# A change to a kernel

A Trainium2 kernel in Tile for eight cores. Each change is traced through the code before it is run; then its result is given, and at the end why.

## The inputs

From the reference program:

~~~python
D_MODEL = 2048
BATCH = 1
SEQ = 512
DEPTH = 1
D_MIX = D_MODEL
D_CONV = D_MIX // 2
CONV_WIDTH = 3
N_HEADS = 8
HEAD_DIM = 128
D_ATTN = N_HEADS * HEAD_DIM
N_KV_HEADS = 2
GQA_GROUP = N_HEADS // N_KV_HEADS
D_KV = N_KV_HEADS * HEAD_DIM
N_BRANCH = 3
CMP_LEN = 32
CMP_STRIDE = 16
CMP_HIDDEN = 256
SLC_LEN = 64
N_SLC = 16
WINDOW = 512
Q_BLOCK = 128
ROPE_THETA = 10000.0
D_FF = 4 * D_MODEL
EPS = 1e-6
FORCE_BONUS = 1e4
D_IN = 3 * D_CONV + D_ATTN + 2 * N_BRANCH * D_KV + N_BRANCH * N_HEADS
kernel_name = "hybrid_shortconv_nsa_adaln_block"
_drawn_inputs = setup_float32
def setup_float32(seed: int = 0) -> dict:
    key = jax.random.key(0)
    ks = jax.random.split(key, 24)
    f32 = jnp.float32
    def nrm(k, shape, s):
        return jax.random.normal(k, shape, f32) * s
    L = DEPTH
    return {
        "x": nrm(ks[0], (BATCH, SEQ, D_MODEL), 1.0),
        "c": nrm(ks[1], (BATCH, D_MODEL), 1.0),
        "w_ada": nrm(ks[2], (L, D_MODEL, 6 * D_MODEL), 0.5 * D_MODEL ** -0.5),
        "b_ada": nrm(ks[3], (L, 6 * D_MODEL), 0.02),
        "norm1_g": 1.0 + nrm(ks[4], (L, D_MODEL), 0.02),
        "w_in": nrm(ks[5], (L, D_MODEL, D_IN), D_MODEL ** -0.5),
        "conv_w": nrm(ks[6], (L, CONV_WIDTH, D_CONV), CONV_WIDTH ** -0.5),
        "conv_b": nrm(ks[7], (L, D_CONV), 0.02),
        "cmp_pe_k": nrm(ks[8], (L, CMP_LEN, HEAD_DIM), 0.1),
        "cmp_pe_v": nrm(ks[9], (L, CMP_LEN, HEAD_DIM), 0.1),
        "cmp_w1_k": nrm(ks[10], (L, CMP_LEN * HEAD_DIM, CMP_HIDDEN), (CMP_LEN * HEAD_DIM) ** -0.5),
        "cmp_w2_k": nrm(ks[11], (L, CMP_HIDDEN, HEAD_DIM), CMP_HIDDEN ** -0.5),
        "cmp_w1_v": nrm(ks[12], (L, CMP_LEN * HEAD_DIM, CMP_HIDDEN), (CMP_LEN * HEAD_DIM) ** -0.5),
        "cmp_w2_v": nrm(ks[13], (L, CMP_HIDDEN, HEAD_DIM), CMP_HIDDEN ** -0.5),
        "gnorm_conv_g": 1.0 + nrm(ks[14], (L, D_CONV), 0.02),
        "gnorm_attn_g": 1.0 + nrm(ks[15], (L, D_ATTN), 0.02),
        "w_out": nrm(ks[16], (L, D_MIX, D_MODEL), D_MIX ** -0.5),
        "norm2_g": 1.0 + nrm(ks[17], (L, D_MODEL), 0.02),
        "w_ff1": nrm(ks[18], (L, D_MODEL, D_FF), D_MODEL ** -0.5),
        "w_ff2": nrm(ks[19], (L, D_FF, D_MODEL), D_FF ** -0.5),
        "normf_g": 1.0 + nrm(ks[20], (D_MODEL,), 0.02),
    }
def setup_float32(seed=0):
    import zlib
    import numpy as np
    out = dict(_drawn_inputs(seed))
    spreads = {}
    factors = {'norm1_g': 7.133,
     'conv_b': 191.53,
     'cmp_pe_k': 8.0,
     'cmp_pe_v': 13.234,
     'gnorm_conv_g': 112.316,
     'gnorm_attn_g': 109.901,
     'norm2_g': 18.091,
     'normf_g': 24.011}
    for name, (base, spread) in spreads.items():
        noise = np.random.default_rng([zlib.crc32(name.encode()), seed]).standard_normal(out[name].shape)
        drawn = base * np.exp(spread * noise) if base else spread * noise
        out[name] = __import__('jax').numpy.asarray(drawn.astype(out[name].dtype))
    for name, factor in factors.items():
        out[name] = (out[name] * factor).astype(out[name].dtype)
    return out
def setup_inputs():
    return {k: jnp.asarray(v).astype(jnp.bfloat16) for k, v in setup_float32(0).items()}
~~~

## The kernel

This version passes the check below. Parts that the changes do not touch are left out, as marked.

~~~python
import numpy as np
import ml_dtypes
import concourse.bass as bass
from concourse import mybir
BF = mybir.dt.bfloat16
F32 = mybir.dt.float32
FP = mybir.dt.float16
ALU = mybir.AluOpType
ACT = mybir.ActivationFunctionType
AX = mybir.AxisListType
EPS = 1e-6
ALL = [list(range(8))]
EIGHT = ("core_a", "core_b", "hbm")
def input_shard_spec():
    return {
        "norm1_g": (None, EIGHT),
        "norm2_g": (None, EIGHT),
        "conv_w": (None, None, EIGHT),
        "conv_b": (None, EIGHT),
        "gnorm_conv_g": (None, EIGHT),
        "gnorm_attn_g": (None, EIGHT),
        "normf_g": (EIGHT,),
# ... lines 23 to 47 left out
def kernel(tc, ins, outs):
    nc = tc.nc
    V, S, G, P, SP = nc.vector, nc.scalar, nc.gpsimd, nc.tensor, nc.sync
    out = outs[0]
    ET = mybir.EngineType
# ... lines 53 to 65 left out
    def spd(after=None, **kw):
        d = SP.dma_start(**kw)
        prev = after or (last[-1] if last else None)
        if prev is not None:
            tc.add_manual_dep(
                d.ins, prev.ins.name,
                mybir.DependencyInfo(mybir.DependencyClass.NoSync, mybir.DependencyReason.SCHED_ONLY),
                reason="issue order",
            )
        last.append(d)
        return d
    def wload(o, i, depth=3):
        ins_ = spd(out=o, in_=i)
        if len(chain) >= depth:
            tc.add_manual_dep(
                ins_.ins,
                chain[-depth].ins.name,
                mybir.DependencyInfo(mybir.DependencyClass.Sync, mybir.DependencyReason.DATA),
                reason="dma depth",
            )
        chain.append(ins_)
        return ins_
    def hold(load, until):
        tc.add_manual_dep(
            load.ins, until.ins.name,
            mybir.DependencyInfo(mybir.DependencyClass.Sync, mybir.DependencyReason.DATA),
            reason="exchange first",
        )
    pending = []
    def fill(ns):
        t = 0
        while pending and t < ns:
            try:
                t += next(pending[0])
            except StopIteration:
                pending.pop(0)
    def drain(gen):
        if gen in pending:
            while pending[0] is not gen:
                fill(1)
            while pending and pending[0] is gen:
                fill(1)
# ... lines 108 to 111 left out
    ):
        def ps(tag, shape, dt=F32):
            n = {"mm": 2, "s": 3, "t": 2, "o": 1}[tag]
            return PS.tile(shape, dt, tag=tag, bufs=n, name="ps_" + tag)
        ident = K.tile([128, 128], BF, name="ident")
        idf = K.tile([128, 128], F32, name="idf")
        cc = K.tile([128, 2], F32, name="cc")
        mhalf = K.tile([128, 4], F32, name="mhalf")
        ones = K.tile([128, 1], BF, name="ones")
        wff1 = K.tile([128, 16, 1024], BF, name="wff1")
        vec = K.tile([128, 40], F32, name="vec")
        xo = K.tile([128, 4, 256], BF, name="xo")
        g12 = K.tile([128, 2, 256], BF, name="g12")
        nfB = K.tile([128, 256], F32, name="nfB")
        m2 = K.tile([128, 4], F32, name="m2")
        e1 = K.tile([128, 8, 4], F32, name="e1")
        hb = K.tile([128, 4 * 8 * 259], BF, name="hb")
        hT = hb[:, 0:8192].bitcast(FP).rearrange("p (k t) -> p k t", k=16)
        h2T = hb[:].rearrange("p (c r f) -> p c r f", c=4, r=8)
        h2p = [K.tile([128, 259], BF, name=f"h2p{c}") for c in range(4)]
        x1b = [K.tile([128, 256], BF, name=f"x1b{c}") for c in range(4)]
        g2c = K.tile([128, 2], FP, name="g2c")
        sc = K.tile([128, 16], FP, name="sc")
        jk2 = K.tile([128, 256], BF, name="jk2")
# ... lines 136 to 138 left out
            V.memset(h2p[c][:, 128:258:129], 0.0)
        def rsq(o, ss, scale, tmp, eng=V):
            eng.tensor_scalar(out=tmp, in0=ss, scalar1=scale, scalar2=EPS, op0=ALU.mult, op1=ALU.add)
            G.tensor_tensor(out=o, in0=tmp, in1=mhalf[:, 0 : o.shape[-1]], op=ALU.pow)
        with tc.sbuf_pool(name="early", bufs=1) as E, tc.sbuf_pool(name="wk", bufs=2) as W:
            tab = E.tile([128, 1280], FP, name="tab")
            msk = E.tile([128, 256], BF, name="msk")
            cosT, sinT = tab[:, 0:512], tab[:, 512:1024]
            rotM, identF = tab[:, 1024:1152], tab[:, 1152:1280]
            causal = msk[:, 0:128]
            cmpb = msk[:, 128:256].rearrange("p (c n) -> p c n", c=4)
            ycA = E.tile([128, 8, 516], BF, name="ycA")
            yaA = [E.tile([128, 8, 129], BF, name=f"yaA{c}") for c in range(4)]
            wgA = E.tile([128, 8, 48], BF, name="wgA")
            kvA = E.tile([128, 8, 512], FP, name="kvA")
            hidA = E.tile([128, 8, 62], F32, name="hidA")
            xnA = E.tile([128, 4, 8, 256], FP, tag="b16", bufs=2, name="xnA")
            ctx1 = tc.collective(
                replica_groups=ALL,
                shared_outs=[xnA[:], e1[:], wgA[:], kvA[:], hidA[:], ycA[:]]
                + [t[:] for t in yaA] + [hb[:]],
                sems=17,
            )
            cc1 = ctx1.__enter__()
            sem = list(cc1.sems)
            def ag(o, i, pat="R p f -> S p R f", a2a=False):
                s = sem.pop(0)
                kw = dict(rearrange=pat) if a2a else dict(repeat=pat)
                inc = cc1.remote_dma_broadcast_einops(o, i, remote_sem=s, **kw)
                cc1.wait_inc(s, inc, acquire=[o])
            crow = E.tile([16, 128], BF, name="crow")
            rows1 = E.tile([14, 128], BF, name="rows1")
            rowsP = E.tile([16, 128], BF, name="rowsP")
            rows3 = E.tile([10, 128], BF, name="rows3")
            ada1 = E.tile([128, 16, 2, 256], BF, tag="b16", bufs=2, name="ada")
            xs = E.tile([128, 2, 512], BF, name="xs")
            xnS = E.tile([128, 2, 512], FP, name="xnS")
            pairF = E.tile([128, 128], F32, name="pairF")
            asrc = ins["w_ada"][0, :, :].rearrange("(k p) (j m) -> p k j m", p=128, j=6)
            S.dma_start(out=tab[:], in_=d_tab[:, :])
            S.dma_start(out=ident[:], in_=d_msk[:, 256:384])
            S.dma_start(out=crow[:], in_=ins["c"][0, :].rearrange("(k p) -> k p", p=128))
            warm = E.tile([128, 4], F32, name="warm")
            S.activation(warm[:], mhalf[:], ACT.Tanh)
            S.dma_start(out=rows1[12:14, :], in_=ins["norm1_g"][0, :].rearrange("(k p) -> k p", p=128))
            bsrc = ins["b_ada"][0, :].rearrange("(j s h m) -> h s j m", j=6, s=8, h=2)
            for h in range(2):
                S.dma_start(out=rows1[6 * h : 6 * h + 6, :], in_=bsrc[h, bass.ds(pidA, 1), :, :])
            f1src = ins["w_ff1"][0, :, :].rearrange("(k p) n -> p k n", p=128)
            wff1_ = []
            def f1load(mp, depth, khs=(0, 1)):
                for kh in khs:
                    wff1_.append(wload(
                        wff1[:, 8 * kh : 8 * kh + 8, 256 * mp : 256 * mp + 256],
                        f1src[:, 8 * kh : 8 * kh + 8, 256 * mp : 256 * mp + 256],
                        depth=depth,
                    ))
            pidS = SP.partition_id()
            for h in range(2):
                spd(
                    out=xs[64 * h : 64 * h + 64, :, :],
                    in_=ins["x"][0, bass.ds(pidS * 64, 64), :].rearrange("t (q h c) -> h t q c", q=2, h=2)[h],
                )
            def ada_load(t, js):
                ls_ = []
                for kh in range(2):
                    for n, j in js:
                        w_ = wload(
                            t[:, 8 * kh : 8 * kh + 8, n, :],
                            asrc[:, 8 * kh : 8 * kh + 8, j, bass.ds(pidS * 256, 256)],
                        )
                        ls_.append(w_)
                return ls_
            ada_load(ada1, [(0, 0), (1, 1)])
            wgp = E.tile([128, 2, 24], BF, name="wgp")
            spd(
                out=wgp[:],
                in_=ins["w_in"][0, bass.ds(pidS * 256, 256), 5632:5656].rearrange("(h p) n -> p h n", p=128),
            )
            wsrc = ins["w_in"][0, :, :].rearrange("(k p) n -> p k n", p=128)
            wkv = E.tile([128, 16, 256], BF, tag="w8", bufs=2, name="wkv")
            fsel = pidS // 2 + pidS // 5 + pidS // 7
            wkv_ = []
            for kh in range(2):
                wkv_ += [None]
                wkv_[kh] = wload(wkv[:, 8 * kh : 8 * kh + 8, :], wsrc[:, 8 * kh : 8 * kh + 8, bass.ds(4096 + fsel * 256, 256)])
            spd(out=cc[:], in_=d_cc[bass.ds(pidS, 1), :, :].rearrange("o p f -> (o p) f"))
            wqc = [E.tile([128, 16, 128], BF, tag="wqc", bufs=4, name=f"wqc{n}") for n in range(4)]
            wq_ = wload(wqc[0][:], wsrc[:, :, bass.ds(3072 + pidS * 128, 128)])
            isk = (pidS // 2) % 2 == 0
            isv = (pidS // 2) % 2 == 1
            cond_a = {}
            def needs(inst, key):
                for d in cond_a[key]:
                    tc.add_manual_dep(
                        inst.ins, d.ins.name,
                        mybir.DependencyInfo(mybir.DependencyClass.Sync, mybir.DependencyReason.DATA),
                        reason="loaded under a condition",
                    )
            def either(key, out_, k_, v_):
                a_ = spd(out=out_, in_=k_, cond=isk)
                b_ = spd(after=last[-2], out=out_, in_=v_, cond=isv)
                cond_a.setdefault(key, []).append(a_)
                tc.declare_no_dep(b_.ins, a_.ins, reason="only one of the two runs")
            spd(out=msk[:], in_=d_msk[:, 0:256])
            either("pe", rowsP[:], ins["cmp_pe_k"][0, :, :], ins["cmp_pe_v"][0, :, :])
            cw1 = E.tile([128, 16, 256], BF, tag="w8", bufs=2, name="cw1")
            for kh in range(2):
                either(
                    "cw1",
                    cw1[:, 8 * kh : 8 * kh + 8, :],
                    *[
                        ins[nm][0, :, :].rearrange("(l p) n -> p l n", p=128)[:, 8 * kh : 8 * kh + 8, :]
                        for nm in ("cmp_w1_k", "cmp_w1_v")
                    ],
                )
            wb_ = []
            for n, off in ((1, 1024), (2, 2048)):
                for kh in range(2):
                    wb_.append(wload(
                        wqc[n][:, 8 * kh : 8 * kh + 8, :],
                        wsrc[:, 8 * kh : 8 * kh + 8, bass.ds(off + pidS * 128, 128)],
                    ))
            spd(out=rows3[0:2, :], in_=ins["norm2_g"][0, :].rearrange("(k p) -> k p", p=128))
            spd(out=rows3[2:5, :], in_=ins["conv_w"][0, :, :])
            spd(out=rows3[5:6, :], in_=ins["conv_b"][:, :])
            spd(out=rows3[6:7, :], in_=ins["gnorm_conv_g"][:, :])
            spd(out=rows3[7:8, :], in_=ins["gnorm_attn_g"][:, :])
            spd(out=rows3[8:10, :], in_=ins["normf_g"][:].rearrange("(k p) -> k p", p=128))
            for kh in range(2):
                wload(wqc[3][:, 8 * kh : 8 * kh + 8, :], wsrc[:, 8 * kh : 8 * kh + 8, bass.ds(pidS * 128, 128)])
            cw2 = E.tile([128, 2, 2, 128], BF, name="cw2")
            for n, nm in enumerate(("cmp_w2_k", "cmp_w2_v")):
                spd(out=cw2[:, n, :, :], in_=ins[nm][0, :, :].rearrange("(t p) n -> p t n", p=128))
            ada2 = E.tile([128, 16, 1, 256], BF, tag="b16", bufs=2, name="ada2")
            ada_load(ada2, [(0, 2)])
            wout = E.tile([128, 16, 256], BF, tag="w8", bufs=2, name="wout")
            wosrc = ins["w_out"][0, :, :].rearrange("(k p) n -> p k n", p=128)
            for kh in (1, 0):
                wload(wout[:, 8 * kh : 8 * kh + 8, :], wosrc[:, 8 * kh : 8 * kh + 8, :])
            spd(
                out=xo[:], in_=ins["x"][0, :, bass.ds(pidS * 256, 256)].rearrange("(c p) m -> p c m", p=128)
            )
            ada3 = E.tile([128, 16, 2, 256], BF, tag="b16", bufs=2, name="ada3")
            ada_load(ada3, [(0, 3), (1, 4)])
            f1load(0, 2)
            f1load(1, 4)
            f1load(2, 6)
            f1load(3, 6)
            def b_of(j):
                return vec[:, j : j + 7 : 6]
# ... lines 290 to 296 left out
                                pg[:, 2 * (n - ns[0]) + h, :],
                                lhsT=lhs(kt, n, h),
                                rhs=sc[:, kt : kt + 1].to_broadcast([128, w]),
                                start=(kt == 0 and n == ns[0] and h == 0),
                                stop=(kt == 15 and n == ns[-1] and h == 1),
                            )
                            yield 33
            def steps(g, n=1000):
                for _ in range(n):
                    if next(g, None) is None:
                        return
            jk = E.tile([128, 2, 512], BF, tag="jkz", name="jk")
            sab = E.tile([128, 2], F32, name="sab")
            rr = E.tile([128, 1], F32, name="rr")
            tmp1 = E.tile([128, 1], F32, name="tmp1")
            V.memset(pairF[:], 0.0)
            for a in range(2):
                for b in range(2):
                    V.tensor_copy(pairF[64 * a : 64 * a + 64, 64 * b : 64 * b + 64], ident[64 * a : 64 * a + 64, 64 * a : 64 * a + 64])
            def modulate(kt):
                R, h = kt // 2, kt % 2
                j = (kt % 4) * 64
                src = xnA[:, kt // 4, :, j : j + 64]
                dst = hT[:, kt, :].rearrange("p (r t) -> p r t", r=8)
                if kt % 4 == 3:
                    return S.activation(
                        dst, src, ACT.Identity, bias=e1[:, R, 2 + h : 3 + h], scale=e1[:, R, h : h + 1]
                    )
                else:
                    return V.tensor_scalar(
                        out=dst, in0=src, scalar1=e1[:, R, h : h + 1],
                        scalar2=e1[:, R, 2 + h : 3 + h], op0=ALU.mult, op1=ALU.add,
                    )
            pc = ps("t", [128, 16], BF)
            P.transpose(pc[:], crow[:], ident[0:16, 0:16])
            cT = E.tile([128, 16], F32, name="cT")
            V.tensor_copy(cT[:], pc[:])
            th = E.tile([128, 16], F32, name="th")
            S.activation(th[:], cT[:], ACT.Tanh, scale=0.5)
            V.tensor_scalar(out=th[:], in0=th[:], scalar1=0.5, scalar2=0.5, op0=ALU.mult, op1=ALU.add)
            V.tensor_tensor(out=sc[:], in0=th[:], in1=cT[:], op=ALU.mult)
            S.activation(jk[:, 0, :], xs[:, 0, :], ACT.Square, accum_out=sab[:, 0:1])
            V.scalar_tensor_tensor(
                out=jk[:, 1, :], in0=xs[:, 1, :], scalar=1.0, in1=xs[:, 1, :],
                op0=ALU.mult, op1=ALU.mult, accum_out=sab[:, 1:2],
            )
            pss = ps("t", [128, 1])
            for n in range(2):
                P.matmul(pss[:], lhsT=pairF[:], rhs=sab[:, n : n + 1], start=(n == 0), stop=(n == 1))
            rsq(rr[:], pss[:], 1.0 / 2048, tmp1[:])
            dg = E.tile([128, 128], FP, name="dg")
            V.tensor_scalar(out=dg[:], in0=ident[:], scalar1=rr[:], scalar2=None, op0=ALU.mult)
            for q in range(2):
                pt = ps("mm", [128, 4, 128])
                for k in range(4):
                    P.matmul(
                        pt[:, k, :], lhsT=xs[:, q, k * 128 : (k + 1) * 128], rhs=dg[:], start=True, stop=True
                    )
                cp = (S.copy, V.tensor_copy)[q](
                    xnS[:, q, :].rearrange("p (h k t) -> p k h t", h=2, k=4),
                    pt[:].rearrange("p k (h t) -> p k h t", h=2),
                )
                if q == 0:
                    hold(wkv_[0], cp)
            def xpiece(g):
                ag(xnA[:, g, :, :], xnS[:, g // 2, 256 * (g % 2) : 256 * (g % 2) + 256])
            xpiece(0)
            pv = ps("t", [128, 14], BF)
            P.transpose(pv[:], rows1[:], ident[0:14, 0:14])
            V.tensor_copy(vec[:, 0:14], pv[:])
            pg = ps("t", [128, 4, 1])
            e1p = E.tile([128, 4], F32, name="e1p")
            t1 = E.tile([128, 2], F32, name="t1")
            ge1 = gemv(ada1, pg)
            steps(ge1, 32)
            steps(ge1)
            V.tensor_tensor(out=e1p[:, 2:4], in0=pg[:, 0:2, 0], in1=b_of(0), op=ALU.add)
            V.tensor_tensor(out=t1[:], in0=pg[:, 2:4, 0], in1=b_of(1), op=ALU.add)
            e1done = V.scalar_tensor_tensor(
                out=e1p[:, 0:2], in0=t1[:], scalar=1.0, in1=vec[:, 12:14], op0=ALU.add, op1=ALU.mult
            )
            hold(wkv_[1], e1done)
            ag(e1[:], e1p[:])
            xpiece(1)
            V.tensor_copy(idf[:], ident[:])
            pwm = ps("o", [128, 512])
            for _ in range(7):
# ... lines 384 to 388 left out
            for kt in range(1, 16):
                md = modulate(kt)
                if kt == 2:
                    hold(wq_, md)
            ag(wgA[:], wgp[:].rearrange("p h n -> p (h n)"))
            ckv = E.tile([128, 512], FP, tag="c1", name="ckv")
            skv = E.tile([128, 512], FP, tag="c2", name="skv")
            V.tensor_scalar(out=ckv[:], in0=cosT, scalar1=cc[:, 0:1], scalar2=cc[:, 1:2], op0=ALU.mult, op1=ALU.add)
            V.tensor_scalar(out=skv[:], in0=sinT, scalar1=cc[:, 0:1], scalar2=None, op0=ALU.mult)
            def projg(w, pm, k0=0, k1=16):
                for kt in range(k0, k1):
                    P.matmul(pm[:], lhsT=w(kt), rhs=hT[:, kt, :], start=(kt == 0), stop=(kt == 15))
                    yield 263
            def rope1(pm, scale):
                u = W.tile([128, 512], FP, name="u")
                S.activation(u[:], pm[:], ACT.Copy, scale=scale)
                return u
            def rope2(u, co, si, dst):
                pr = ps("t", [128, 512])
                P.matmul(pr[:], lhsT=rotM, rhs=u[:], start=True, stop=True)
                a = W.tile([128, 512], FP, bufs=1, name="ra")
                b = W.tile([128, 512], FP, bufs=1, name="rb")
                V.tensor_tensor(out=a[:], in0=u[:], in1=co, op=ALU.mult)
                V.tensor_tensor(out=b[:], in0=pr[:], in1=si, op=ALU.mult)
                return V.tensor_tensor(out=dst, in0=a[:], in1=b[:], op=ALU.add)
            kvS = E.tile([128, 8, 512], FP, name="kvS")
            pm0 = ps("mm", [128, 512])
# ... lines 416 to 432 left out
            wg = E.tile([128, 16, 3], BF, name="wg")
            V.tensor_copy(wg[:], wgA[:].rearrange("p r (h n) -> p (r h) n", h=2)[:, :, bass.ds(pidV * 3, 3)])
            ag(kvA[:], kvS[:], "R p S f -> S p R f", a2a=True)
            steps(gq)
            uq = rope1(pmq, 128.0 ** -0.5)
            Gt = E.tile([128, 2, 2, 32], FP, name="Gt")
            G.memset(Gt[:], 0.0)
            kvc = E.tile([128, 3, 512], FP, name="kvc")
            V.memset(kvc[:, 2, :], 0.0)
            for g in range(2):
                kvdone = V.tensor_copy(kvc[:, g, 0:496], kvS[:, 4 * g, bass.ds((pidV % 2) * 16, 496)])
            hold(wb_[2], kvdone)
            pv2 = ps("t", [128, 16], BF)
            needs(P.transpose(pv2[:], rowsP[:], ident[0:16, 0:16]), "pe")
            V.tensor_copy(kvc[:, 2, 0:16], pv2[:])
            def vec2():
                pv3 = ps("t", [128, 10], BF)
                P.transpose(pv3[:], rows3[:], ident[0:10, 0:10])
                V.tensor_copy(vec[:, 14:24], pv3[:])
            pgt = ps("o", [128, 4, 3])
            for c in range(4):
                for kt in range(16):
                    P.matmul(
                        pgt[:, c, :], lhsT=hT[:, kt, c * 128 : (c + 1) * 128], rhs=wg[:, kt, :],
                        start=(kt == 0), stop=(kt == 15),
                    )
            qT = E.tile([128, 512], FP, name="qT")
            rope2(uq, cosT, sinT, qT[:])
            gate = E.tile([128, 4, 3], F32, name="gate")
            S.activation(gate[:], pgt[:], ACT.Tanh, scale=0.5)
            V.tensor_scalar(out=gate[:], in0=gate[:], scalar1=0.5, scalar2=0.5, op0=ALU.mult, op1=ALU.add)
            vm = E.tile([128, 1], F32, name="vm")
            V.tensor_scalar(out=vm[:], in0=cmpb[:, 0, 0:1], scalar1=0.0, scalar2=None, op0=ALU.is_ge)
            V.tensor_tensor(out=gate[:, 0, 0:1], in0=gate[:, 0, 0:1], in1=vm[:], op=ALU.mult)
            hidS = E.tile([128, 8, 62], F32, name="hidS")
            phs = []
            for t in range(2):
                ph = ps("s", [128, 93])
                for l in range(16):
                    mm = P.matmul(
                        ph[:].rearrange("p (g j) -> p g j", g=3),
                        lhsT=cw1[:, l, t * 128 : (t + 1) * 128], rhs=kvc[:, :, l : l + 481 : 16],
                        start=(l == 0), stop=(l == 15),
                    )
                    if t == 0 and l == 0:
                        needs(mm, "cw1")
                phs.append(ph)
                pec = E.tile([128, 1], F32, name=f"pec{t}")
                V.tensor_copy(pec[:], ph[:, 62:63])
                for g in range(2):
                    V.tensor_scalar(
                        out=hidS[:, 4 * g : 4 * g + 4, 31 * t : 31 * t + 31],
                        in0=ph[:, 31 * g : 31 * g + 31].unsqueeze(1).to_broadcast([128, 4, 31]),
                        scalar1=pec[:], scalar2=None, op0=ALU.add,
                    )
            ag(hidA[:], hidS[:], "R p S f -> S p R f", a2a=True)
            ycp = E.tile([128, 516], BF, name="ycp")
            cv = {}
            def conv():
                pm = ps("mm", [128, 512])
                yield from projg(lambda kt: wqc[1][:, kt, :], pm)
                cv["uc"] = E.tile([128, 512], BF, tag="c1", name="ucs")
                S.copy(cv["uc"][:], pm[:])
                pm = ps("mm", [128, 512])
                yield from projg(lambda kt: wqc[2][:, kt, :], pm)
                cv["h"] = pm
                pm = ps("mm", [128, 512])
                yield from projg(lambda kt: wqc[3][:, kt, :], pm)
                cv["b"] = pm
            def conv1():
                vpad = E.tile([128, 514], BF, tag="c2", name="vpad")
                G.memset(vpad[:, 0:2], 0.0)
                V.tensor_tensor(out=vpad[:, 2:514], in0=cv["h"][:], in1=cv["uc"][:], op=ALU.mult)
                z = E.tile([128, 512], F32, tag="jkz", name="z")
                S.activation(z[:], vpad[:, 2:514], ACT.Identity, bias=vec[:, 19:20], scale=vec[:, 18:19])
                cv["z"], cv["v"] = z, vpad
            def conv2():
                z, vpad = cv["z"], cv["v"]
                for k in (1, 0):
                    V.scalar_tensor_tensor(
                        out=z[:], in0=vpad[:, k : k + 512], scalar=vec[:, 16 + k : 17 + k], in1=z[:],
                        op0=ALU.mult, op1=ALU.add,
                    )
            def conv3():
                z = cv["z"]
                V.tensor_tensor(out=z[:], in0=cv["b"][:], in1=z[:], op=ALU.mult)
                ysq = E.tile([128, 512], BF, tag="c1", name="ysq")
                S.activation(ysq[:], z[:], ACT.Square)
                V.tensor_scalar(out=ycp[:, 0:512], in0=z[:], scalar1=vec[:, 20:21], scalar2=None, op0=ALU.mult)
                conv.ysq = ysq
            def conv_end():
                pq = ps("t", [128, 4])
                for c in range(4):
                    P.matmul(
                        pq[:, c : c + 1], lhsT=conv.ysq[:, c * 128 : (c + 1) * 128], rhs=ones[:],
                        start=True, stop=True,
                    )
                V.tensor_copy(ycp[:, 512:516], pq[:])
                ag(ycA[:], ycp[:])
            gcol = E.tile([128, 6], FP, name="gcol")
            def mod_g(n, tag):
                pg = ps(tag, [128, 2, 32])
                yield from gemv(ada2, pg, (n,))
                V.tensor_tensor(
                    out=gcol[:, 2 * n : 2 * n + 2], in0=pg[:, :, 0], in1=b_of(2 if n == 0 else 5), op=ALU.add
                )
            def bcast(n, dst, tag="t"):
                pb = ps(tag, [128, 256])
                for h in range(2):
                    P.matmul(
                        pb[:, h * 128 : (h + 1) * 128],
                        lhsT=gcol[:, 2 * n + h : 2 * n + h + 1].to_broadcast([128, 128]), rhs=identF,
                        start=True, stop=True,
                    )
                S.copy(dst, pb[:])
            def fold1(kh):
                V.tensor_tensor(
                    out=wout[:, 4 * kh : 4 * kh + 4, :], in0=wout[:, 4 * kh : 4 * kh + 4, :],
                    in1=g12[:, 0:1, :].to_broadcast([128, 4, 256]), op=ALU.mult,
                )
            def mod_n2():
                pg = ps("s", [128, 4, 32])
                yield from gemv(ada3, pg)
                V.tensor_tensor(out=m2[:, 2:4], in0=pg[:, 0:2, 0], in1=b_of(3), op=ALU.add)
                t2 = E.tile([128, 2], F32, name="t2")
                V.tensor_tensor(out=t2[:], in0=pg[:, 2:4, 0], in1=b_of(4), op=ALU.add)
                V.scalar_tensor_tensor(
                    out=m2[:, 0:2], in0=t2[:], scalar=1.0, in1=vec[:, 14:16], op0=ALU.add, op1=ALU.mult
                )
                S.copy(h2p[0][:, 128:258:129], m2[:, 2:4])
            g_conv, g_g1, g_n2 = conv(), mod_g(0, "o"), mod_n2()
            pending += [g_conv]
            kcT = E.tile([128, 32], FP, name="kcT")
            vcm = E.tile([32, 128], FP, name="vcm")
            def gelu():
                hx = E.tile([128, 2, 62], F32, name="hx")
                ha = E.tile([128, 2, 62], F32, name="ha")
                V.tensor_tensor(out=hx[:], in0=hidA[:, 0:4:2, :], in1=hidA[:, 1:4:2, :], op=ALU.add)
                V.tensor_tensor(out=ha[:], in0=hx[:], in1=hx[:], op=ALU.mult)
                V.scalar_tensor_tensor(
                    out=ha[:], in0=ha[:], scalar=1.0 / 0.044715, in1=hx[:], op0=ALU.add, op1=ALU.mult
                )
                S.activation(ha[:], ha[:], ACT.Tanh, scale=0.7978845608028654 * 0.044715)
                return hx, ha
            def gelu2(hx, ha):
                V.scalar_tensor_tensor(
                    out=Gt[:, :, :, 0:31], in0=ha[:].rearrange("p k (t j) -> p k t j", t=2), scalar=1.0,
                    in1=hx[:].rearrange("p k (t j) -> p k t j", t=2), op0=ALU.add, op1=ALU.mult,
                )
            def cmp2():
                pk = ps("s", [128, 2, 128])
                for t in range(2):
                    P.matmul(
                        pk[:, 0, 0:32], lhsT=cw2[:, 0, t, :], rhs=Gt[:, 0, t, :], start=(t == 0), stop=(t == 1)
                    )
                for t in range(2):
                    P.matmul(
                        pk[0:32, 1, :], lhsT=Gt[:, 1, t, :], rhs=cw2[:, 1, t, :], start=(t == 0), stop=(t == 1)
                    )
                S.activation(kcT[:], pk[:, 0, 0:32], ACT.Copy, scale=0.5)
                S.activation(vcm[:], pk[0:32, 1, :], ACT.Copy, scale=0.5)
            kT = {1: kvA[:, 4, :], 2: kvA[:, 6, :]}
            vN = {}
            for b, sl in ((1, 5), (2, 7)):
                vN[b] = E.tile([128, 4, 128], FP, name=f"vN{b}")
            def vtrans():
                for b, sl in ((1, 5), (2, 7)):
                    pt = ps("t", [128, 4, 128], FP)
                    for kb in range(4):
                        P.transpose(pt[:, kb, :], kvA[:, sl, kb * 128 : (kb + 1) * 128], identF)
                    S.copy(vN[b][:], pt[:])
            def busy(n):
                pw = ps("mm", [128, 512])
                for _ in range(n):
                    P.matmul(pw[:], lhsT=identF, rhs=tab[:, 0:512], start=True, stop=True)
            st = [dict() for _ in range(4)]
            ptc = E.tile([32, 4, 128], BF, name="ptc")
            def a_s(c):
                a_s1(c)
                a_s2(c)
            def a_s1(c):
# ... lines 614 to 616 left out
                d["nm"] = W.tile([128, 2], F32, name="nm")
                d["rs"] = W.tile([128, 2], F32, name="rs")
                d["p"], d["sp"] = {}, {}
                for b in (1, 2):
# ... lines 621 to 623 left out
                    P.matmul(sp[:, n - 128 : n], lhsT=qc, rhs=kT[b][:, n - 128 : n], start=True, stop=False)
                    P.matmul(sp[:, n - 128 : n], lhsT=ident[:], rhs=causal, start=False, stop=True)
                    d["sp"][b] = sp
            def a_s2(c):
                n = (c + 1) * 128
                d = st[c]
                for b in (1, 2):
                    sp = d["sp"][b]
                    V.tensor_reduce(out=d["nm"][:, b - 1 : b], in_=sp[:], axis=AX.X, op=ALU.max, negate=True)
                    pb = W.tile([128, n], BF, tag=f"pb{b}", name=f"pb{b}")
                    S.activation(
                        pb[:], sp[:], ACT.Exp, bias=d["nm"][:, b - 1 : b], accum_out=d["rs"][:, b - 1 : b]
                    )
                    d["p"][b] = pb
            def a_d(c):
                d = st[c]
                V.reciprocal(d["rs"][:], d["rs"][:])
                V.tensor_tensor(out=d["rs"][:], in0=d["rs"][:], in1=gate[:, c, 1:3], op=ALU.mult)
                d["dg"] = {}
                for b in (1, 2):
                    dg = W.tile([128, 128], BF, tag="dgw", bufs=4, name="dgw")
                    V.tensor_scalar(
                        out=dg[:], in0=ident[:], scalar1=d["rs"][:, b - 1 : b], scalar2=None, op0=ALU.mult
                    )
                    d["dg"][b] = dg
            def a_t(c):
                d = st[c]
                d["pt"] = {}
                for b in (1, 2):
                    pt = ps("t", [128, (c + 1) * 128])
                    for kb in range(c + 1):
                        P.matmul(
                            pt[:, kb * 128 : (kb + 1) * 128], lhsT=d["p"][b][:, kb * 128 : (kb + 1) * 128],
                            rhs=d["dg"][b][:], start=True, stop=True,
                        )
                    pts = E.tile([128, (c + 1) * 128], BF, name=f"pts{c}{b}")
                    if b == 1:
                        V.tensor_copy(pts[:], pt[:])
                    else:
                        S.copy(pts[:], pt[:])
                    d["pt"][b] = pts
            cm = {}
            def x_s():
                sp = ps("s", [128, 4, 32])
                for c in range(4):
                    P.matmul(
                        sp[:, c, :], lhsT=qT[:, c * 128 : (c + 1) * 128], rhs=kcT[:], start=True, stop=False
                    )
                    P.matmul(sp[:, c, :], lhsT=ident[:], rhs=cmpb[:, c, :], start=False, stop=True)
                nm = E.tile([128, 4], F32, name="nmc")
                rs = E.tile([128, 4], F32, name="rsc")
                V.tensor_reduce(out=nm[:], in_=sp[:], axis=AX.X, op=ALU.max, negate=True)
                pc_ = E.tile([128, 4, 32], BF, name="pcmp")
                for c in range(4):
                    S.activation(
                        pc_[:, c, :], sp[:, c, :], ACT.Exp, bias=nm[:, c : c + 1], accum_out=rs[:, c : c + 1]
                    )
                cm["p"], cm["rs"] = pc_, rs
            def x_d():
                rs = cm["rs"]
                V.reciprocal(rs[:], rs[:])
                V.tensor_tensor(out=rs[:], in0=rs[:], in1=gate[:, :, 0], op=ALU.mult)
                cm["dg"] = []
                for c in range(4):
                    dg = W.tile([128, 128], BF, tag="dgc", bufs=4, name="dgc")
                    V.tensor_scalar(out=dg[:], in0=ident[:], scalar1=rs[:, c : c + 1], scalar2=None, op0=ALU.mult)
                    cm["dg"].append(dg)
            def x_t():
                pt = ps("t", [32, 4, 128])
                for c in range(4):
                    P.matmul(pt[:, c, :], lhsT=cm["p"][:, c, :], rhs=cm["dg"][c][:], start=True, stop=True)
                S.copy(ptc[:], pt[:])
            def a_o(c):
                d = st[c]
                po = ps("s", [128, 128])
                P.matmul(po[:], lhsT=vcm[:], rhs=ptc[:, c, :], start=True, stop=False)
                for b in (1, 2):
                    for kb in range(c + 1):
                        P.matmul(
                            po[:], lhsT=vN[b][:, kb, :], rhs=d["pt"][b][:, kb * 128 : (kb + 1) * 128],
                            start=False, stop=(b == 2 and kb == c),
                        )
                d["yap"] = W.tile([128, 129], BF, bufs=4, name="yap")
                d["sq"] = W.tile([128, 128], BF, bufs=4, name="sq")
                S.activation(d["sq"][:], po[:], ACT.Square)
                S.activation(d["yap"][:, 0:128], po[:], ACT.Copy, scale=vec[:, 21:22])
            def a_q(c):
                d = st[c]
                pq = ps("o", [128, 1])
                P.matmul(pq[:], lhsT=d["sq"][:], rhs=ones[:], start=True, stop=True)
                cp = V.tensor_copy(d["yap"][:, 128:129], pq[:])
                ag(yaA[c][:], d["yap"][:])
            rc = E.tile([128, 4], F32, name="rc")
            sc4 = E.tile([128, 4], F32, name="sc4")
            tc4 = E.tile([128, 4], F32, name="tc4")
            ra = E.tile([128, 4], F32, name="ra1")
            sa4 = E.tile([128, 4], F32, name="sa4")
            ta4 = E.tile([128, 4], F32, name="ta4")
            def ra_of(c):
                for k in (c, c + 1):
                    V.tensor_reduce(
                        out=sa4[:, k : k + 1], in_=yaA[k][:, :, 128:129].rearrange("p r c -> p c r"),
                        axis=AX.X, op=ALU.add,
                    )
                rsq(ra[:, c : c + 2], sa4[:, c : c + 2], 1.0 / 1024, ta4[:, c : c + 2])
            def rc_of():
                rd = V.tensor_reduce(
                    out=sc4[:], in_=ycA[:, :, 512:516].rearrange("p r c -> p c r"), axis=AX.X, op=ALU.add
                )
                hold(wff1_[0], rd)
                for k in (0, 2):
                    rsq(rc[:, k : k + 2], sc4[:, k : k + 2], 1.0 / 1024, tc4[:, k : k + 2])
# ... lines 736 to 786 left out
            def r2_of(hf, eng=V):
                s2 = K.tile([128, 2], F32, name=f"s2{hf}")
                r2 = K.tile([128, 2], F32, name=f"r2{hf}")
                part = h2T[:, 2 * hf : 2 * hf + 2, :, 258]
                if eng is V:
                    V.tensor_reduce(out=s2[:], in_=part, axis=AX.X, op=ALU.add)
                else:
                    s8 = K.tile([128, 2, 4], F32, name="s8")
                    eng.tensor_tensor(out=s8[:], in0=part[:, :, 0:4], in1=part[:, :, 4:8], op=ALU.add)
                    eng.tensor_tensor(out=s8[:, :, 0:2], in0=s8[:, :, 0:2], in1=s8[:, :, 2:4], op=ALU.add)
                    eng.tensor_tensor(out=s2[:], in0=s8[:, :, 0], in1=s8[:, :, 1], op=ALU.add)
                rsq(r2[:], s2[:], 1.0 / 2048, s2[:], eng)
                return r2
            def o_a(c, mid=None):
                pw = ps("mm", [128, 256])
                for R in range(8):
                    if mid and R == 6:
                        mid()
                    P.matmul(
                        pw[:], lhsT=yaA[c][:, R, 0:128], rhs=wout[:, 8 + R, :],
                        start=(R == 0), stop=(R == 7),
                    )
                st[c]["pw"] = pw
            def o_u(c):
                u1 = W.tile([128, 256], F32, bufs=4, name="u1")
                V.scalar_tensor_tensor(
                    out=u1[:], in0=st[c]["pw"][:], scalar=ra[:, c : c + 1], in1=xo[:, c, :],
                    op0=ALU.mult, op1=ALU.add,
                )
                st[c]["u1"] = u1
            def o_c(c, mid=None):
                d = st[c]
                pw = ps("s", [128, 256])
                for R in range(8):
                    if mid and R == 5:
                        mid()
                    P.matmul(
                        pw[:], lhsT=ycA[:, R, c * 128 : (c + 1) * 128], rhs=wout[:, R, :],
                        start=(R == 0), stop=(R == 7),
                    )
                d["pc"] = pw
            def o_s(c):
                d = st[c]
                V.scalar_tensor_tensor(
                    out=x1b[c][:], in0=d["pc"][:], scalar=rc[:, c : c + 1], in1=d["u1"][:], op0=ALU.mult, op1=ALU.add
                )
                with nc.allow_low_precision(reason="partial sum of squares travels as bf16"):
                    S.activation(jk2[:], x1b[c][:], ACT.Square, accum_out=h2p[c][:, 258:259])
            def o_t(c):
                px = ps("t", [128, 2, 128], BF)
                for h in range(2):
                    P.transpose(px[:, h, :], x1b[c][:, h * 128 : (h + 1) * 128], ident[:])
                V.tensor_scalar(
                    out=h2p[c][:, 0:128], in0=px[:, 0, :], scalar1=m2[:, 0:1], scalar2=None, op0=ALU.mult,
# ... lines 841 to 844 left out
                if c == 1:
                    hold(wff1_[1], d_)
                ag(h2T[:, c, :, :], h2p[c][:])
            def f1(hf, m, pf=None, k0=0, k1=16):
                w = 129 if hf == 0 else 128
                pf = pf or ps("mm", [128, 2, w])
                for kt in range(k0, k1):
                    R, h = kt // 2, kt % 2
                    P.matmul(
                        pf[:], lhsT=wff1[:, kt, m * 128 : (m + 1) * 128],
                        rhs=h2T[:, 2 * hf : 2 * hf + 2, R, 129 * h : 129 * h + w],
                        start=(kt == 0), stop=(kt == 15),
                    )
                return pf
# ... lines 859 to 889 left out
        with tc.sbuf_pool(name="late", bufs=1) as L, tc.sbuf_pool(name="wk2", bufs=2) as W:
            ada4 = [W.tile([128, 4, 256], BF, tag="fo", bufs=4, name="ada4") for _ in range(4)]
            wff2 = L.tile([128, 64, 256], BF, name="wff2")
            f2src = ins["w_ff2"][0, :, :].rearrange("(k p) n -> p k n", p=128)
            wff2_ = []
            for q in range(8):
                w_ = wload(wff2[:, 8 * q : 8 * q + 8, :], f2src[:, 8 * q : 8 * q + 8, :], 20 if q > 4 else 3)
                wff2_.append(w_)
            ada4_ = [
                wload(ada4[k][:], asrc[:, 4 * k : 4 * k + 4, 5, bass.ds(pidS * 256, 256)], 20) for k in range(4)
            ]
            aT = [L.tile([128, 8, 8, 256], BF, name=f"aT{h}") for h in range(2)]
            fA = [L.tile([128, 8, 257], BF, name=f"fA{c}") for c in range(3)]
            fH = [L.tile([128, 8, 128], BF, name=f"fH{h}") for h in range(2)]
            ssl = L.tile([128, 2], F32, name="ssl")
            sA = L.tile([128, 8, 2], F32, name="sA")
            r2B = L.tile([128, 4, 128], F32, name="r2B")
            shw = L.tile([128, 8], F32, name="shw")
            with tc.collective(
                replica_groups=ALL, shared_outs=[t[:] for t in aT] + [t[:] for t in fA] + [t[:] for t in fH] + [sA[:]], sems=14
            ) as cc1:
                sem = list(cc1.sems)
                def ag2(o, i, pat):
                    s = sem.pop(0)
                    inc = cc1.remote_dma_broadcast_einops(o, i, remote_sem=s, repeat=pat)
                    cc1.wait_inc(s, inc, acquire=[o])
                def r2_bc(hf, r2):
                    hi = W.tile([128, 2], BF, name="r2hi")
                    lo = W.tile([128, 2], BF, name="r2lo")
# ... lines 919 to 921 left out
                    for c in range(2):
                        for n, part in enumerate((hi, lo)):
                            P.matmul(
                                pr[:, c, :], lhsT=part[:, c : c + 1].to_broadcast([128, 128]), rhs=ident[:],
                                start=(n == 0), stop=(n == 1),
                            )
                    S.copy(r2B[:, 2 * hf : 2 * hf + 2, :], pr[:])
                def f1e(hf, m, pf, dst):
                    if hf == 0:
                        V.tensor_copy(shw[:, m : m + 1], pf[:, 0, 128:129])
                    t = W.tile([128, 2, 128], F32, name="t")
                    V.tensor_tensor(
                        out=t[:], in0=pf[:, :, 0:128], in1=r2B[:, 2 * hf : 2 * hf + 2, :], op=ALU.mult
                    )
                    rl = W.tile([128, 256], F32, name="rl")
                    S.activation(rl[:], t[:].rearrange("p a b -> p (a b)"), ACT.Relu, bias=shw[:, m : m + 1])
                    return V.tensor_tensor(out=dst, in0=rl[:], in1=rl[:], op=ALU.mult)
                def g2_a():
                    pg = ps("o", [128, 2, 1])
                    steps(gemv(None, pg, (0,), lambda kt, n, h: ada4[kt // 4][:, kt % 4, h * 128 : (h + 1) * 128]))
                    V.tensor_tensor(out=g2c[:], in0=pg[:, :, 0], in1=b_of(5), op=ALU.add)
                def g2_b():
                    pb = ps("o", [128, 256])
                    for h in range(2):
                        P.matmul(
                            pb[:, h * 128 : (h + 1) * 128],
                            lhsT=g2c[:, h : h + 1].to_broadcast([128, 128]), rhs=ident[:],
                            start=True, stop=True,
                        )
                    S.copy(g12[:, 1, :], pb[:])
                for hf in range(2):
                    for mp in range(4):
                        ap_ = W.tile([128, 2, 256], BF, tag="ap", bufs=8, name="ap")
# ... lines 955 to 988 left out
                def resid(c, pf, lo, n, fp, ss):
                    tt = W.tile([128, n], F32, name=f"tt{n}")
                    V.tensor_tensor(out=tt[:], in0=pf[:], in1=g12[:, 1, lo : lo + n], op=ALU.mult)
                    V.tensor_tensor(out=tt[:], in0=tt[:], in1=x1b[c][:, lo : lo + n], op=ALU.add)
                    jk3 = W.tile([128, n], BF, name=f"jk3{n}")
                    with nc.allow_low_precision(reason="partial sum of squares travels as bf16"):
                        S.activation(jk3[:], tt[:], ACT.Square, accum_out=ss)
                    V.tensor_tensor(out=fp, in0=tt[:], in1=nfB[:, lo : lo + n], op=ALU.mult)
                def rfac(src):
                    sf = W.tile([128, 1], F32, name="sf")
                    rf = W.tile([128, 1], F32, name="rf")
                    V.tensor_reduce(out=sf[:], in_=src, axis=AX.XY, op=ALU.add)
                    rsq(rf[:], sf[:], 1.0 / 2048, sf[:])
                    return rf
                def store(c, q, fo):
                    return (SP, S)[q].dma_start(
                        out=out[0, c * 128 : (c + 1) * 128, 1024 * q : 1024 * q + 1024],
                        in_=fo.rearrange("p r f -> p (r f)"),
                    )
                def send(c, pf):
                    fp = W.tile([128, 257], BF, name="fp")
                    resid(c, pf, 0, 256, fp[:, 0:256], fp[:, 256:257])
                    ag2(fA[c][:], fp[:], "R p f -> S p R f")
                def final(c):
                    rf = rfac(fA[c][:, :, 256:257])
                    fos = []
                    for q in range(2):
                        fo = W.tile([128, 4, 256], BF, tag="fo", bufs=4, name="fo")
                        V.tensor_scalar(
                            out=fo[:], in0=fA[c][:, 4 * q : 4 * q + 4, 0:256], scalar1=rf[:], scalar2=None,
                            op0=ALU.mult,
                        )
                        fos.append(fo)
                    return fos
                def stores(c, fos):
                    return [store(c, q, fos[q][:]) for q in range(2)]
                fps = W.tile([128, 2, 128], BF, name="fps")
                fol = W.tile([128, 8, 256], BF, bufs=1, name="fol")
                def half(h):
                    pf = ff2(3, 128 * h, 128)
                    resid(3, pf, 128 * h, 128, fps[:, h, :], ssl[:, h : h + 1])
                    if h:
                        ag2(sA[:], ssl[:], "R p f -> S p R f")
                    ag2(fH[h][:], fps[:, h, :], "R p f -> S p R f")
# ... lines 1033 to 1052 left out
~~~

## The check

Each version is built for the chip and then run in the instruction-level simulator with its race detector on. The run must end, and the outputs must be finite and agree with the reference within bounds. A version can fail by a data race, a semaphore race, a deadlock, NaN or inf, wrong values, a read of memory that it has not written, or a refusal by the build. The simulator fills memory that was never written with NaN and refuses most reads of bytes that still belong to an earlier tile. Tile gives a tile its slot at its first write; tiles of one tag take their slots in the order in which the code first writes them, while other ready work may be reordered; a deadlock over slots is found when the kernel is built.

## Change 1, to the kernel above

~~~diff
--- before.py
+++ after.py
@@ -151,7 +151,7 @@
             yaA = [E.tile([128, 8, 129], BF, name=f"yaA{c}") for c in range(4)]
             wgA = E.tile([128, 8, 48], BF, name="wgA")
             kvA = E.tile([128, 8, 512], FP, name="kvA")
-            hidA = E.tile([128, 8, 62], F32, name="hidA")
+            hidA = E.tile([128, 8, 62], BF, name="hidA")
             xnA = E.tile([128, 4, 8, 256], FP, tag="b16", bufs=2, name="xnA")
             ctx1 = tc.collective(
                 replica_groups=ALL,
@@ -194,11 +194,10 @@
                         depth=depth,
                     ))
             pidS = SP.partition_id()
-            for h in range(2):
-                spd(
-                    out=xs[64 * h : 64 * h + 64, :, :],
-                    in_=ins["x"][0, bass.ds(pidS * 64, 64), :].rearrange("t (q h c) -> h t q c", q=2, h=2)[h],
-                )
+            spd(
+                out=xs[:].rearrange("p q c -> p (q c)"),
+                in_=ins["x"][0, bass.ds(pidS * 64, 64), :].rearrange("t (h m) -> (t h) m", h=2),
+            )
             def ada_load(t, js):
                 ls_ = []
                 for kh in range(2):
@@ -269,7 +268,7 @@
                 wload(wqc[3][:, 8 * kh : 8 * kh + 8, :], wsrc[:, 8 * kh : 8 * kh + 8, bass.ds(pidS * 128, 128)])
             cw2 = E.tile([128, 2, 2, 128], BF, name="cw2")
             for n, nm in enumerate(("cmp_w2_k", "cmp_w2_v")):
-                spd(out=cw2[:, n, :, :], in_=ins[nm][0, :, :].rearrange("(t p) n -> p t n", p=128))
+                spd(out=cw2[:, n, :, :], in_=ins[nm][0, :, :].rearrange("(p t) n -> p t n", p=128))
             ada2 = E.tile([128, 16, 1, 256], BF, tag="b16", bufs=2, name="ada2")
             ada_load(ada2, [(0, 2)])
             wout = E.tile([128, 16, 256], BF, tag="w8", bufs=2, name="wout")
@@ -309,10 +308,8 @@
             sab = E.tile([128, 2], F32, name="sab")
             rr = E.tile([128, 1], F32, name="rr")
             tmp1 = E.tile([128, 1], F32, name="tmp1")
-            V.memset(pairF[:], 0.0)
-            for a in range(2):
-                for b in range(2):
-                    V.tensor_copy(pairF[64 * a : 64 * a + 64, 64 * b : 64 * b + 64], ident[64 * a : 64 * a + 64, 64 * a : 64 * a + 64])
+            for b in range(2):
+                V.tensor_tensor(out=pairF[:, b:128:2], in0=ident[:, 0:128:2], in1=ident[:, 1:128:2], op=ALU.add)
             def modulate(kt):
                 R, h = kt // 2, kt % 2
                 j = (kt % 4) * 64
@@ -354,12 +351,12 @@
                     )
                 cp = (S.copy, V.tensor_copy)[q](
                     xnS[:, q, :].rearrange("p (h k t) -> p k h t", h=2, k=4),
-                    pt[:].rearrange("p k (h t) -> p k h t", h=2),
+                    pt[:].rearrange("p k (t h) -> p k h t", h=2),
                 )
                 if q == 0:
                     hold(wkv_[0], cp)
             def xpiece(g):
-                ag(xnA[:, g, :, :], xnS[:, g // 2, 256 * (g % 2) : 256 * (g % 2) + 256])
+                ag(xnA[:, g, :, :], xnS[:, g % 2, 256 * (g // 2) : 256 * (g // 2) + 256])
             xpiece(0)
             pv = ps("t", [128, 14], BF)
             P.transpose(pv[:], rows1[:], ident[0:14, 0:14])
@@ -464,14 +461,14 @@
             vm = E.tile([128, 1], F32, name="vm")
             V.tensor_scalar(out=vm[:], in0=cmpb[:, 0, 0:1], scalar1=0.0, scalar2=None, op0=ALU.is_ge)
             V.tensor_tensor(out=gate[:, 0, 0:1], in0=gate[:, 0, 0:1], in1=vm[:], op=ALU.mult)
-            hidS = E.tile([128, 8, 62], F32, name="hidS")
+            hidS = E.tile([128, 8, 62], BF, name="hidS")
             phs = []
             for t in range(2):
                 ph = ps("s", [128, 93])
                 for l in range(16):
                     mm = P.matmul(
                         ph[:].rearrange("p (g j) -> p g j", g=3),
-                        lhsT=cw1[:, l, t * 128 : (t + 1) * 128], rhs=kvc[:, :, l : l + 481 : 16],
+                        lhsT=cw1[:, l, t:256:2], rhs=kvc[:, :, l : l + 481 : 16],
                         start=(l == 0), stop=(l == 15),
                     )
                     if t == 0 and l == 0:
~~~

### Trace

1. Hunks, in diff order.
 - `hidA`: F32 to BF; shape [128, 8, 62] and its place in `shared_outs` are kept.
 - `xs` load: two `spd` calls become one. The row-to-partition map changes.
 - `cw2` load: `(t p)` becomes `(p t)` on the 256 hidden rows.
 - `pairF`: the memset and four copies become two strided adds of `ident` columns.
 - Eviction of `pt`: `(h t)` becomes `(t h)`; tag "mm" is unchanged.
 - `xpiece`: the indices `g // 2` and `g % 2` trade places.
 - `hidS`: F32 to BF.
 - `cw1` stationary slice: `t * 128 : (t + 1) * 128` becomes `t:256:2`.

2. Exchange dtype. Could `ag(hidA[:], hidS[:], "R p S f -> S p R f", a2a=True)` now move bytes between unlike dtypes? Both ends are BF. One row of 62 elements goes from 248 to 124 bytes, and one core's `hidA` is 8*62*2 = 992 bytes per partition. `wgp` already travels as 48 BF elements, 96 bytes, so short BF rows are in use. The semaphore is still one `sem.pop(0)` with one `wait_inc` and `acquire=[o]`. Sender and receiver agree.

3. Writers and readers of the BF pair. `hidS[:, 4g:4g+4, 31t:31t+31]` is written for g, t in {0, 1}: slots 0-3 and 4-7, columns 0-30 and 31-61, so all 8*62 elements. Input is F32 PSUM, `pec` is F32, output is BF in SBUF. The t = 1 start is byte 62, a multiple of 2, and the Trainium skill's SBUF page requires only alignment to the element size. The rule on 4-byte writes concerns PSUM, and this is SBUF. The op is an elementwise add with no accumulator output. `gelu` reads `hidA[:, 0:4:2, :]` and `hidA[:, 1:4:2, :]` into F32 `hx`. VectorE computes in FP32 internally, so mixed dtypes are legal.

4. Does rounding the partials to bf16 break the bounds? Each partial gains a relative error of at most 2^-8. Two are summed, pass the gelu and are contracted over 256 hidden units, where the errors average. SEQ 512 over SLC_LEN 64 gives 8 blocks against `N_SLC` = 16, so no discrete choice hangs on these values. Inputs are bf16 already. The exact bounds are not printed; the effect looks small.

5. New `xs` map. Source `x[0, ds(pidS*64, 64), :]` is [64, 2048]; `"t (h m) -> (t h) m"` with h = 2 gives m = 1024. Strides are t 2048 and h 1024, and 2*1024 = 2048, so the merged dim has step 1024 and count 128. The destination view is [128, 1024]; its later dims stay inside the partition row. Partition 2t+h, (q, c) holds feature h*1024 + q*512 + c of token t. First: partition 0 is token 0, features 0-1023. Middle: partition 65 is token 32, features 1024-2047. Last: partition 127 is token 63, features 1024-2047. All 128*1024 elements are written.

6. Issue chain. `spd` appends one entry instead of two. `either` takes `last[-2]` relative to its own just-issued load, so the count before it does not matter. No removed call was named by `hold` or `needs`.

7. Does `pairF` pair the right partitions? `pairF[p, 2j+b] = ident[p, 2j] + ident[p, 2j+1]`, which is 1 exactly when p//2 = j. b = 0 covers columns 0, 2, ..., 126 and b = 1 covers 1, 3, ..., 127, so the removed memset leaves no unwritten column. Checks: column 0 has ones at rows 0, 1; column 65 at 64, 65; column 127 at 126, 127. The slice `1:128:2` has 64 elements, as has the output. Both inputs start at partition 0, so the same-quadrant advice of the Trainium skill's VectorE page is met. `ident` is loaded by `S.dma_start` earlier in the code, and Tile orders the read after it. `pss` then sums the two halves of each token, and `rr[2t]` equals `rr[2t+1]`. `dg` is a diagonal by partition, so it needs no pairing.

8. Eviction. `pt[p, k, j] = xs[j, q, 128k+p] * rr[j]` with j = 2t+h. The view `(t h)` with h = 2 puts t at step 2 and h at step 1, which matches. Output position is h*256 + k*64 + t. The input is now a strided F32 PSUM read of three free dims, [128,4],[1,2],[2,64]. That is slower per the 8-byte cacheline note, but element-aligned. Output is FP in SBUF.

9. `xpiece`: does piece g still carry features 512g to 512g+511? Block (q, h) now starts at 1024h + 512q. With q = g % 2, h = g // 2: g = 0 gives (0, 0), 0; g = 1 gives (1, 0), 512; g = 2 gives (0, 1), 1024; g = 3 gives (1, 1), 1536. `modulate` takes group `kt // 4` and subblock `(kt % 4) * 64`, that is feature 128*kt: kt = 0, 7, 15 land at 0, 896, 1920. Correct throughout.

10. Order of `xpiece` against the copies. `xpiece(1)` now reads `xnS[:, 1, 0:256]`, written by the `V.tensor_copy` of q = 1. Both copies precede every `xpiece` in the code, so Tile draws the read-after-write. `hold(wkv_[0], cp)` still waits only for the q = 0 copy, which depends on `xs` and not on `wkv`; no cycle forms. The calls for g = 2, 3 are in lines not printed.

11. Hidden permutation. `cw1[:, l, t:256:2]` gives output partition m hidden unit 2m+t, 128 columns ending at 254 for t = 0 and 255 for t = 1. Column 62, the bias term `pec`, uses the same stationary slice, so it is permuted alike. `hidS` half t, partition m, is unit 2m+t; every core does so, and so `hx` adds like with like. `Gt[:, k, t, j]` keeps partition and t. `cw2[p, n, t, :]` now holds w2 row 2p+t. Both contractions in `cmp2` sum p and t over units 0 to 255 once. k and v share the loop over `nm`.

12. Legality of the strided stationary. Element step 2 lies inside the column-step range of -1023 to 1024 that the Trainium skill's TensorE page gives for Fast Weight Load; the partition dim is untouched. The `cw2` source is two contiguous rows per partition.

13. Weighing. Four paired edits were followed: `xs`/`pairF`/`pt`/`xpiece`, `cw1`/`cw2`, and the BF pair. Each agrees at both ends. The riskiest new access is `xpiece(1)` reading `xnS[:, 1, 0:256]`; it is closed by the q = 1 copy into `xnS[:, q, :]` that precedes it and by the index sum 1024h + 512q = 512g. `_tables` and `input_shard_spec` are partly unseen. The remaining doubt is the bf16 rounding of `hidA`. The forecast is a pass.

Verdict before the run: it passes the check (chance of passing: 91 in 100).

### Result

The version passed the check.

## Why change 1 passed

A near version read memory that it had not written, or went out of bounds:

~~~text
concourse.bass_interp.WorkerFailure: Worker process crashed during simulation: 1 (exit code 1), 3 (exit code 1), 5 (exit code 1), 6 (exit code 1), 7 (exit code 1), 8 (exit code 1)
Worker 1 raised ValueError: xs_160: access pattern [[65536, 2], [512, 128], [1, 512]] at element offset 0, with 2-byte elements, spans bytes [0, 131072) of each partition, counted from the tensor's first byte there, but the tensor's bytes there are [0, 2048). On trn2 a run past the end does not wrap into the next partition: it lands on whatever is allocated after the tensor in the same one. Keep the access inside the tensor, or allocate one tensor that covers the whole range
[cut]
~~~

From that version to this one:

~~~diff
--- before.py
+++ after.py
@@ -196,6 +196,6 @@
             pidS = SP.partition_id()
             spd(
-                out=xs[:].rearrange("(h t) q c -> h t q c", h=2),
-                in_=ins["x"][0, bass.ds(pidS * 64, 64), :].rearrange("t (q h c) -> h t q c", q=2, h=2),
+                out=xs[:].rearrange("p q c -> p (q c)"),
+                in_=ins["x"][0, bass.ds(pidS * 64, 64), :].rearrange("t (h m) -> (t h) m", h=2),
             )
             def ada_load(t, js):
@@ -309,8 +309,6 @@
             rr = E.tile([128, 1], F32, name="rr")
             tmp1 = E.tile([128, 1], F32, name="tmp1")
-            V.memset(pairF[:], 0.0)
-            for a in range(2):
-                for b in range(2):
-                    V.tensor_copy(pairF[64 * a : 64 * a + 64, 64 * b : 64 * b + 64], ident[64 * a : 64 * a + 64, 64 * a : 64 * a + 64])
+            for b in range(2):
+                V.tensor_tensor(out=pairF[:, b:128:2], in0=ident[:, 0:128:2], in1=ident[:, 1:128:2], op=ALU.add)
             def modulate(kt):
                 R, h = kt // 2, kt % 2
@@ -354,10 +352,10 @@
                 cp = (S.copy, V.tensor_copy)[q](
                     xnS[:, q, :].rearrange("p (h k t) -> p k h t", h=2, k=4),
-                    pt[:].rearrange("p k (h t) -> p k h t", h=2),
+                    pt[:].rearrange("p k (t h) -> p k h t", h=2),
                 )
                 if q == 0:
                     hold(wkv_[0], cp)
             def xpiece(g):
-                ag(xnA[:, g, :, :], xnS[:, g // 2, 256 * (g % 2) : 256 * (g % 2) + 256])
+                ag(xnA[:, g, :, :], xnS[:, g % 2, 256 * (g // 2) : 256 * (g // 2) + 256])
             xpiece(0)
             pv = ps("t", [128, 14], BF)
~~~

The place most likely to break was the merged `xs` load. Its destination `xs[:].rearrange("p q c -> p (q c)")` keeps the partition in dim 0 and merges only bytes inside one row, 2*512*2 = 2048 bytes, exactly the tensor's row.

The near version wrote `xs[:].rearrange("(h t) q c -> h t q c", h=2)`, which puts h in dim 0 and t in a later dim. Its message shows `[[65536, 2], [512, 128], [1, 512]]`: dim 0 steps 64 rows of 1024 elements, and t and q merge into 128 steps of 512 taken inside one partition. That spans 131072 bytes against 2048. The message reports the effect, and the skill's SBUF and DMA pages state the rule: partitions come from dim 0 alone.

The older kernel was protected by two loads, each with `out=xs[64 * h : 64 * h + 64, :, :]`.

The new map puts token t, half h, on partition 2t+h, so three readers had to follow. `pairF[:, b:128:2]` pairs partitions 2j and 2j+1, `(t h)` unpicks the columns, and `xnS[:, g % 2, 256 * (g // 2) : ...]` starts piece g at feature 512g. The `cw1` slice `t:256:2` is matched by `(p t)` on `cw2`, and `hidS` and `hidA` are BF at both ends.

On a chip. No chip run of this version is shown, and a pass in the simulator leaves that open.

The trace in hindsight. The forecast was right. Step 5 decided it: "its later dims stay inside the partition row" is the property the near version lacked, and steps 7 to 9 carry the new map to its readers.

One false step. Step 13 says "Four paired edits were followed" but names three groups: `xs`/`pairF`/`pt`/`xpiece`, `cw1`/`cw2` and the BF pair. These cover every hunk of the diff, so the forecast does not turn on the miscount. In step 4 "the effect looks small" is a guess, which the pass settles for these inputs.

Left-out lines bear on the calls for g = 2, 3 in step 10.

To carry over. When two DMAs into partition halves of an SBUF tile are merged into one, check that only dim 0 of the SBUF side moves between partitions, then follow the new row order through every reader.
